# A change to a kernel

A Trainium2 kernel in raw Bass. Each change is traced through the code before it is run; then its result is given, and at the end why.

## The inputs

From the reference program:

~~~python
D_MODEL = 2048
BATCH = 1
SEQ = 256
DEPTH = 1
DIFF_HEADS = 8
DIFF_D = 64
NSA_HEADS = 8
NSA_KV = 2
NSA_GROUP = NSA_HEADS // NSA_KV
NSA_DK = 128
NSA_DV = 128
CMP_LEN = 32
CMP_STRIDE = 16
CMP_HIDDEN = 256
SLC_LEN = 64
SLC_TOPK = 16
WINDOW = 512
N_BUCKETS = 32
MAX_DISTANCE = 128
D_FF = 5632
CONV_W = 3
Q_BLOCK = 128
EPS = 1e-6
NEG = -1e30
FORCE = 1e30
TINY = 1e-30
DIFF_QK = DIFF_HEADS * 2 * DIFF_D
DIFF_V = DIFF_HEADS * 2 * DIFF_D
NSA_Q = NSA_HEADS * NSA_DK
NSA_K = NSA_KV * NSA_DK
NSA_V = NSA_KV * NSA_DV
N_GATES = NSA_HEADS * 3
SPLIT_SIZES = (DIFF_QK, DIFF_QK, DIFF_V, NSA_Q, NSA_K, NSA_V, NSA_K, NSA_V, NSA_K, NSA_V, N_GATES)
IN_COLS = 2 * DIFF_QK + DIFF_V + NSA_Q + 3 * (NSA_K + NSA_V) + N_GATES
MIX_WIDTH = DIFF_HEADS * 2 * DIFF_D + NSA_HEADS * NSA_DV
ATTN_WIDTH = D_MODEL // 2
HEAD_DIM = 64
N_Q_HEADS = ATTN_WIDTH // HEAD_DIM
N_KV_HEADS = 2
GROUP = N_Q_HEADS // N_KV_HEADS
KV_WIDTH = N_KV_HEADS * HEAD_DIM
WINDOW_2 = 128
BLOCK = 128
def setup_inputs(seed=0):
    out = dict(first_inputs(seed))
    for name, value in second_inputs(seed + 1).items():
        if name != "x":
            out[name + "_2"] = value
    return out
def setup_inputs(seed=0):
    import zlib
    import numpy as np
    out = dict(_drawn_inputs(seed))
    spreads = {}
    factors = {'lambda_q2': 8.0,
     'cmp_pos_k': 8.0,
     'conv_b': 5.884,
     'rnn_lb_logits_2': 8.0,
     'rnn_norm_gain_2': 3.908}
    for name, (base, spread) in spreads.items():
        noise = np.random.default_rng([zlib.crc32(name.encode()), seed]).standard_normal(out[name].shape)
        drawn = base * np.exp(spread * noise) if base else spread * noise
        out[name] = __import__('jax').numpy.asarray(drawn.astype(out[name].dtype))
    for name, factor in factors.items():
        out[name] = (out[name] * factor).astype(out[name].dtype)
    return out
~~~

## The kernel

This version passes the check below. Parts that the changes do not touch are left out, as marked.

~~~python
import math
import numpy as np
import concourse.bass as bass
from concourse import mybir
from contextlib import ExitStack
F32 = mybir.dt.float32
F32R = mybir.dt.float32r
ALU = mybir.AluOpType
ACT = mybir.ActivationFunctionType
AX = mybir.AxisListType
P = 128
D = 2048
S = 256
TT = S // P
# ... lines 15 to 17 left out
TINY = 1e-30
HD = 8
HN = 8
NKV = 2
GATES = HN * 3
NB_BUCKETS = 32
CMP_LEN, CMP_STRIDE, HID = 32, 16, 256
NC = (S - CMP_LEN) // CMP_STRIDE + 1
LAM_INIT = 0.8 - 0.6 * math.exp(0.0)
C_DQ, C_DK, C_DV, C_NQ = 0, 1024, 2048, 3072
C_KC, C_VC, C_KS, C_VS, C_KW, C_VW, C_G = 4096, 4352, 4608, 4864, 5120, 5376, 5632
# ... lines 29 to 32 left out
C_QA, C_KA, C_VA, C_QR, C_FR, C_IR, C_GR = 0, 1024, 1152, 1280, 2304, 3328, 4352
IN2 = 5376
SK = 384
LEVELS = (64, 32, 16, 8, 4, 2, 1)
STAGES = 8
SPLITS = 4
TILE = 1024
NW = 512
TC = TILE // NW
FW = 256
FC = TILE // FW
FT = 2 * KC // FC
class Gemm:
    def __init__(self, kind, first, blocks, tiles, acc=0):
        self.kind, self.first, self.blocks, self.tiles, self.acc = kind, first, blocks, tiles, acc
# ... lines 48 to 53 left out
    for name, kind, blocks, tiles in order:
# ... lines 55 to 93 left out
    for n, ln in enumerate(LEVELS):
# ... lines 95 to 106 left out
def build(nc, w, out, scratch):
    G = plan()
    ctx = ExitStack()
    sems = {}
    def ev(name):
        if name not in sems:
            sems[name] = ctx.enter_context(nc.semaphore(name))
        return sems[name]
    with ctx:
        def sb(name, shape, dt=F32, on=ctx):
            return on.enter_context(nc.sbuf_tensor(name, shape, dt))
        stage = sb("stage", [P, STAGES, TILE])
# ... lines 119 to 121 left out
        ident = sb("ident", [P, P])
# ... lines 123 to 135 left out
        QT = sb("QT", [P, 32, S], F32, mixer1)
        proj = sb("proj", [P, TT, IN1], F32, mixer1)
        bias = sb("bias", [P, 16, SK], F32, mixer1)
        work = sb("work", [P, 3072], F32, mixer1)
        gates = sb("gates", [P, TT, GATES], F32, mixer1)
        mixer1.close()
        scores = work[:, 0:4 * SK].rearrange("p (a m k) -> p a m k", a=2, m=2)
        probs = work[:, 4 * SK:6 * SK].rearrange("p (a k) -> p a k", a=2)
        probsT = work[:, 6 * SK:8 * SK].rearrange("p (a k) -> p a k", a=2)
# ... lines 145 to 149 left out
        hot = work[0:NB_BUCKETS, 1024:1024 + SK]
        flip = work[:, 1536:1664]
        urow = work[0:16, 2048:2048 + SK]
        blocks = grow[:, 0:2 * CMP_LEN * NKV * NC].rearrange("p (v l g c) -> p v l g c", v=2, l=CMP_LEN, g=NKV)
        w2 = proj[:, 0, C_KC:C_KC + 512].rearrange("p (v a n) -> p v a n", v=2, a=2)
        hid = proj[:, 1, C_KC:C_KC + 4 * 2 * NC].rearrange("p (v a c) -> p v a c", v=2, a=2)
        kcT = proj[:, 1, C_KC + 128:C_KC + 128 + 2 * NC]
        vc = proj[0:NC, 1, C_KC + 192:C_KC + 192 + NKV * P].rearrange("p (g d) -> p g d", g=NKV)
# ... lines 158 to 164 stand in the diff
        far = sb("far", [P, SK], F32, mixer2)
        scores2 = sb("scores2", [P, 2, SK], F32, mixer2)
        probsT2 = sb("probsT2", [P, 2, SK], F32, mixer2)
        sinks = sb("sinks", [P, 2, HA], F32, mixer2)
        sums = sb("sums", [P, 9, P], F32, mixer2)
# ... lines 170 to 195 left out
        PS = ctx.enter_context(nc.psum_tensor("PS", [P, 8, 512], F32))
        ln = {"dve": 0, "act": 0, "pool": 0}
        def then(eng, name, ins):
            ln[name] += 1
            ins.then_inc(ev("self_" + name), 1)
            eng.wait_ge(ev("self_" + name), ln[name])
        GAIN = {"n1": 0, "n2": 16, "n3": 32, "n4": 48, "attn": 64, "subln": 72, "rnn": 73, "one": 74}
        C_LB = 76
        def gain_of(turn, c):
            if turn == "mix1":
                at = GAIN["subln"] if c < HD else GAIN["one"]
            elif turn == "mix2":
                at = GAIN["attn"] + c if c < 8 else GAIN["rnn"]
            else:
                at = GAIN[turn] + c
            return cols[:, at:at + 1]
        def src_of(turn, t, c):
            if turn == "mix1":
                at = C_DQ + c * P if c < HD else C_NQ + (c - HD) * P
                return proj[:, t, at:at + P]
            if turn == "mix2":
                at = C_QA + c * P if c < 8 else C_IR + (c - 8) * P
# ... lines 218 to 229 left out
        def used(n):
            return n + SPLITS
# ... lines 232 to 261 left out
        def _(sp):
            def tile_in(slot, n, src, dst):
                sp.wait_ge(ev("lo_done"), n + 1)
                sp.dma_start(dst, src).then_inc(ev(f"landed{slot}"), 16)
# ... lines 266 to 281 left out
            def feat(name):
                m, c0, other, step = UP[name]
                with sp.Fori(0, G[name].blocks) as i:
                    for j in range(FT):
                        q, kh = j // (FT // 2), j % (FT // 2)
                        src = m[kh * FC * P:(kh + 1) * FC * P, bass.ds(i * step + (c0 + q * other), FW)]
# ... lines 288 to 290 left out
            for j in range(G["cmp"].tiles):
                m = (w["cmp_k_w1"], w["cmp_v_w1"])[j // 8][0]
                r = (j % 8) * FC * P
                tile_in(j % STAGES, G["cmp"].first + j, m[r:r + FC * P, :].rearrange("(c p) n -> p c n", p=P),
                        stage[:, j % STAGES, :].rearrange("p (c n) -> p c n", c=FC))
# ... lines 296 to 311 left out
        def _(pool):
# ... lines 313 to 315 left out
            pool.dma_start(ident[:, :], w["ident"]).then_inc(ev("ident_in"), 16)
# ... lines 317 to 322 left out
            pool.dma_start(vecs[0:CMP_LEN, 1, :], w["cmp_pos_k"][0]).then_inc(ev("vecs_in"), 16)
            pool.dma_start(vecs[CMP_LEN:2 * CMP_LEN, 1, :], w["cmp_pos_v"][0]).then_inc(ev("vecs_in"), 16)
# ... lines 325 to 327 left out
            for j, nm in enumerate(("lambda_q1", "lambda_q2", "lambda_k1", "lambda_k2")):
                pool.dma_start(lamv[:, j, :], w[nm][0:1, :].broadcast_to((P, 64))).then_inc(ev("lam_in"), 16)
# ... lines 330 to 332 left out
            pool.wait_ge(ev("scratch_out"), 16)
            pool.dma_start(hankel, bass.AP(scratch.tensor, 0, [[1, P], [SK, 16], [1, S]])).then_inc(ev("hankel_in"), 16)
            pool.wait_ge(ev("half_set"), 1)
            def inv_sqrt(n, dst, src, k):
# ... lines 337 to 348 stand in the diff
                    for a in range(2):
# ... lines 350 to 356 stand in the diff
            inv_sqrt(4, small[:, 4:6], small[:, 2:4], 2)
            pool.wait_ge(ev("g_lo"), 1 + 22)
            pool.dma_start(grow[:, :], w["post_ffn_norm"][0:1, :].broadcast_to((P, D))).then_inc(ev("grow_in"), 16)
            inv_sqrt(5, small[:, 4:6], small[:, 2:4], 2)
            pool.wait_ge(ev("resid"), 4)
            pool.dma_start(grow[:, :], w["mix_post_gain_2"][0:1, :].broadcast_to((P, D))).then_inc(ev("grow_in"), 16)
            pool.dma_start(far[:, :], w["far"]).then_inc(ev("mix2_in"), 16)
            pool.dma_start(sinks[:, 0, :], w["attn_sinks_2"][0:1, :].broadcast_to((P, HA))).then_inc(ev("mix2_in"), 16)
# ... lines 365 to 368 left out
            for n in range(HR * TT):
# ... lines 370 to 372 left out
                if t == 0:
                    if h >= 1:
                        pool.wait_ge(ev("cross_mm"), h)
                    pool.tensor_tensor(kcross[:, :], fac[:, 7, :], key, ALU.mult).then_inc(ev("kcross_done"), 1)
                if n >= 1:
                    pool.wait_ge(ev("att_mm"), n)
                many = key.rearrange("p (o t) -> p o t", o=1).broadcast_to((P, 7, P))
                pool.tensor_tensor(kf[:, 0:7, :], fac[:, 0:7, :], many, ALU.mult).then_inc(ev("kf"), 1)
            inv_sqrt(7, small[:, 4:6], small[:, 2:4], 2)
            inv_sqrt(8, hstat[:, 2, :], hstat[:, 1, :], 16)
            inv_sqrt(9, small[:, 4:6], small[:, 2:4], 2)
            inv_sqrt(10, small[:, 4:6], small[:, 2:4], 2)
            pool.wait_ge(ev("g_lo"), 1 + 22 + 16)
# ... lines 386 to 391 stand in the diff
            squares = [PS[:, 4 * t:4 * t + 4, :].rearrange("p b n -> p (b n)") for t in range(TT)]
            def tok(name, dst):
                g = G[name]
                def tile(i, b, j, n):
                    s = b * g.tiles + j
                    wd = TC * (width(name, b) if i is None else NW)
                    act.wait_ge(ev("tile_used"), used(n - SPLITS + 1))
                    act.wait_ge(ev(f"landed{s % STAGES}"), turn_at(name, i, s))
                    nc.scalar.activation(whi[:, s % SPLITS, 0:wd], stage[:, s % STAGES, 0:wd], ACT.Copy)\
                        .then_inc(ev("hi_done"), 1)
                def take(i, b):
                    col, nb, bank, wd = place(name, i, b)
                    act.wait_ge(ev("tile_used"), used((nb + 1) * g.tiles + g.first))
# ... lines 405 to 409 left out
                if dst is not None:
                    act.wait_ge(ev("acc_free"), 2 + g.acc + g.blocks)
# ... lines 412 to 420 left out
            def feat(name, conv):
                g = G[name]
                gT = gT1 if conv else gT2
                def tiles(i, js):
                    for j in js:
                        act.wait_ge(ev("tile_used"), used(i * FT + (g.first + j - SPLITS + 1)))
                        act.wait_ge(ev(f"landed{j}"), i * 16 + (g.first // STAGES + 1) * 16)
                        nc.scalar.activation(whi[:, j % SPLITS, :], stage[:, j, :], ACT.Copy).then_inc(ev("hi_done"), 1)
                def low_sums(i, s):
                    act.wait_ge(ev("tile_used"), used(i * FT + (g.first + FT)))
                    nc.scalar.activation(lowsum, PS[:, 4 * s:4 * s + 4, S:2 * S], ACT.Copy).then_inc(ev("low_out"), 1)
# ... lines 432 to 440 left out
                def high_parts(i):
                    if conv:
                        act.wait_ge(ev("conv_done"), i + (g.acc + 1))
                        nc.scalar.activation(lowsum[:, 0:2, :], post[:, 0:2, :], ACT.Gelu_apprx_tanh).then_inc(ev("gelu"), 1)
# ... lines 445 to 447 left out
                    nc.scalar.activation(gT[:, span(i * k, k), 0:S], post[:, 0:k, :], ACT.Copy).then_inc(ev("g_hi"), 1)
# ... lines 449 to 464 left out
                if conv:
                    first_tap(g.blocks - 1)
                high_parts(g.blocks - 1)
            act.sem_inc(ev("begun"), 1)
            act.wait_ge(ev("x_in"), 16)
            sum_squares(x, yacc)
            split_turned("n1")
            act.wait_ge(ev("lam_dot"), 1)
# ... lines 473 to 496 stand in the diff
                        for q, (lo, hi) in enumerate(((0, P), (P, SK))):
                            last = nc.scalar.activation(scores[:, s % 2, m, lo:hi], scores[:, s % 2, m, lo:hi], ACT.Exp,
                                                        bias=stat[:, s % 2, 2 * m + q:2 * m + q + 1],
                                                        accum_out=stat[:, s % 2, 4 + 2 * m + q:5 + 2 * m + q])
                    last.then_inc(ev("exp1"), 1)
                if s >= 2:
# ... lines 503 to 509 stand in the diff
                last = nc.scalar.activation(work[:, n * P:(n + 1) * P], proj[:, t, C_DQ + h * P:C_DQ + (h + 1) * P], ACT.Square,
                                            accum_out=hstat[:, 0, n:n + 1])
            last.then_inc(ev("hssq"), 1)
            split_turned("mix1")
# ... lines 514 to 522 left out
            act.wait_ge(ev("acc_free"), 2 + G["down1b"].acc + 4)
# ... lines 524 to 540 left out
            for n in range(4):
                act.wait_ge(ev("logf_mm"), n + 1)
                nc.scalar.activation(logf[:, n // 2, 4 * (n % 2):4 * (n % 2) + 4, :].rearrange("p a b -> p (a b)"),
                                     PS[:, n, :], ACT.Copy).then_inc(ev("logf_out"), 1)
            for s in range(HA + 2):
# ... lines 546 to 552 left out
                if s >= 2:
# ... lines 554 to 556 left out
                    nc.scalar.activation(probsT2[:, s % 2, :], PS[:, 2 + s % 2, 0:SK], ACT.Copy).then_inc(ev("pt_out2"), 1)
            def cross_out(h):
# ... lines 559 to 561 left out
                nc.scalar.activation(crossT[:, :], PS[:, 4, 0:P], ACT.Copy).then_inc(ev("cross_out"), 1)
# ... lines 563 to 569 left out
            for n in range(NR + 2):
                if n < NR:
# ... lines 572 to 575 left out
                    nc.scalar.activation(fac.rearrange("p a b -> p (a b)"), PS[:, 0:2, :].rearrange("p a b -> p (a b)"),
                                         ACT.Exp).then_inc(ev("fac"), 1)
# ... lines 578 to 600 left out
        def _(dve):
# ... lines 602 to 611 left out
                    dve.wait_ge(ev("tile_used"), used((nb + 1) * g.tiles + g.first))
# ... lines 613 to 617 left out
            def feat(name, conv):
                g = G[name]
                gT = gT1 if conv else gT2
                def tiles(i, js):
# ... lines 622 to 650 left out
                def low_parts(i):
                    k = 2 if conv else 4
                    dve.wait_ge(ev("g_hi"), i + (g.acc + 1))
                    nc.vector.tensor_tensor(gT[:, span(i * k, k), S:2 * S], post[:, 0:k, :],
                                            gT[:, span(i * k, k), 0:S].bitcast(F32), ALU.subtract).then_inc(ev("g_lo"), 1)
# ... lines 656 to 676 left out
            def mean_square(k, src, dst, count, ready, n):
                dve.wait_ge(ev(ready), n)
                nc.vector.tensor_scalar(dst, src, 1.0 / count, EPS, ALU.mult, ALU.add).then_inc(ev("var"), 1)
# ... lines 680 to 685 left out
            def split_turned(turn):
                for c in range(KC):
                    dve.wait_ge(ev("acthi_" + turn), c // 2 * 2 + 2)
                    nc.vector.scalar_tensor_tensor(actT[:, c, S:2 * S], PS[:, c // 2, (c % 2) * S:(c % 2 + 1) * S],
                                                   gain_of(turn, c), actT[:, c, 0:S].bitcast(F32),
                                                   ALU.mult, ALU.subtract).then_inc(ev("actlo_" + turn), 1)
            def residual(k, n, gain):
# ... lines 693 to 695 left out
                for t in range(TT):
                    then(dve, "dve", nc.vector.scalar_tensor_tensor(yacc[:, t, :], yacc[:, t, :], small[:, 4 + t:5 + t],
                                                                    grow[:, :], ALU.mult, ALU.mult))
                    nc.vector.tensor_tensor(x[:, t, :], x[:, t, :], yacc[:, t, :], ALU.add).then_inc(ev("resid"), 1)
            def me(ins):
                then(dve, "dve", ins)
            dve.sem_inc(ev("lo_done"), STAGES)
            dve.sem_inc(ev("acc_free"), 2)
            dve.sem_inc(ev("pre_done"), 2)
            dve.sem_inc(ev("g_lo"), 1)
            dve.wait_ge(ev("urow_mm"), 1)
            nc.vector.memset(urow[:, S:SK], NEG).then_inc(ev("urow"), 1)
            nc.vector.tensor_copy(urow[:, 0:S], PS[0:16, 5, 0:S]).then_inc(ev("urow"), 1)
# ... lines 709 to 720 left out
            nc.vector.tensor_reduce(small[:, 8:10], lamv[:, 0:2, :], AX.X, ALU.add).then_inc(ev("lam_dot"), 1)
# ... lines 722 to 728 left out
            for t in range(TT):
                nc.vector.tensor_scalar(yacc[:, t, :], x[:, t, :], small[:, 4 + t:5 + t], None, ALU.mult)\
                    .then_inc(ev("normed"), 1)
            split_turned("n1")
            dve.wait_ge(ev("early_exp"), 1)
            me(nc.vector.tensor_tensor(small[:, 12:13], small[:, 11:12], small[:, 10:11], ALU.subtract))
            me(nc.vector.tensor_scalar(small[:, 12:13], small[:, 12:13], LAM_INIT, None, ALU.subtract))
            me(nc.vector.tensor_tensor(lbs[:, 32:40], lbs[:, 16:24], lbs[:, 24:32], ALU.add))
            me(nc.vector.reciprocal(lbs[:, 32:40], lbs[:, 32:40]))
# ... lines 738 to 788 stand in the diff
                    dve.wait_ge(ev("pt_mm1"), s - 1)
                head = s if s < HD else HD + (s - HD) // 2
                maps = 2 if s < HD else 1
                b = bias[:, head:head + 1, :].broadcast_to((P, maps, SK))
                me(nc.vector.tensor_tensor(scores[:, s % 2, 0:maps, :], PS[:, 2 * (s % 2):2 * (s % 2) + maps, 0:SK], b, ALU.add))
                nm = stat[:, s % 2, 0:4].rearrange("p (m q) -> p m q", q=2)
                nc.vector.tensor_reduce(nm[:, 0:maps, 0], scores[:, s % 2, 0:maps, 0:P], AX.X, ALU.max, negate=True)
                nc.vector.tensor_reduce(nm[:, 0:maps, 1], scores[:, s % 2, 0:maps, P:SK], AX.X, ALU.max, negate=True)\
                    .then_inc(ev("max1"), 1)
            def weigh(s):
# ... lines 799 to 802 left out
                if s < HD:
# ... lines 804 to 810 left out
                    for q, (lo, hi) in enumerate(((0, P), (P, SK))):
                        last = nc.vector.scalar_tensor_tensor(probs[:, s % 2, lo:hi], scores[:, s % 2, 1, lo:hi],
                                                              st[:, 10 + q:11 + q], probs[:, s % 2, lo:hi],
                                                              ALU.mult, ALU.add)
                    last.then_inc(ev("probs1"), 1)
                else:
                    r = s - HD
                    g = gates[:, :, :].rearrange("p t (h b) -> p h t b", b=3)[:, r // 2, :, 1 + r % 2]
# ... lines 819 to 838 stand in the diff
                    take_out(s - 3)
            mean_square(0, hstat[:, 0, :], hstat[:, 1, :], P, "hssq", 1)
            dve.wait_ge(ev("rstd"), 2)
            r = hstat[:, 2, :].rearrange("p (h t o) -> p h t o", t=TT, o=1)
            for t in range(TT):
                o = proj[:, t, C_DQ:C_DQ + HD * P].rearrange("p (h d) -> p h d", h=HD)
                nc.vector.tensor_tensor(o, o, r[:, :, t, :].broadcast_to((P, HD, P)), ALU.mult).then_inc(ev("mixed1"), 1)
            split_turned("mix1")
            tok("out1", False)
            residual(2, 3, 1)
            me(nc.vector.memset(pre[:, :, 0:2], 0.0))
# ... lines 850 to 854 left out
            dve.wait_ge(ev("acc_free"), 2 + G["down1b"].acc)
# ... lines 856 to 860 left out
            dve.wait_ge(ev("acc_free"), 2 + G["in2"].acc + G["in2"].blocks)
            for v in range(NKV):
                src = proj2[:, :, C_KA + v * 64:C_KA + (v + 1) * 64]
# ... lines 864 to 866 left out
            for m, n in enumerate(TURN2):
                if m % 2:
                    dve.wait_ge(ev("qt2_mm"), m + 1)
                    nc.vector.tensor_scalar(QT2[:, 2 * n:2 * n + 2, :].rearrange("p c s -> p (c s)"), PS[:, m % 8, :],
                                            64 ** -0.5 if n < 4 else 1.0, None, ALU.mult).then_inc(ev("qt2_d"), 1)
# ... lines 872 to 879 left out
            nc.vector.tensor_tensor(gr, gr, sig_g, ALU.mult).then_inc(ev("f_done"), 1)
            dve.wait_ge(ev("ln_done"), 1)
            nc.vector.tensor_scalar(QT2[:, 24:32, :], QT2[:, 24:32, :], -1.0, 1.0, ALU.mult, ALU.add).then_inc(ev("key_done"), 1)
# ... lines 883 to 914 left out
            for n in range(NR + 1):
                if n < NR:
# ... lines 917 to 921 left out
                    nc.vector.tensor_tensor(qf, fac, q, ALU.mult).then_inc(ev("qf"), 1)
# ... lines 923 to 950 left out
            dve.wait_ge(ev("acc_free"), 2 + G["down2b"].acc)
# ... lines 952 to 954 left out
        def _(pe):
            def tok(name, lhs, first=0):
                g, pairs = G[name], PAIRS[name]
                T = g.tiles
                def one(i, b, base):
                    _, nb, bank, wd = place(name, i, b)
                    pe.wait_ge(ev("acc_free"), nb + (g.acc + 1))
                    for j in range(T):
                        s = (b * T + j) % SPLITS
                        pe.wait_ge(ev("lo_done"), base + (j + 1 + STAGES))
# ... lines 965 to 973 left out
                        last.then_inc(ev("tile_used"), 1)
# ... lines 975 to 980 left out
            def feat(name):
                g = G[name]
                with pe.Fori(0, g.blocks // 2) as r:
                    for s in range(2):
                        i = r * 2 + s
                        pe.wait_ge(ev("pre_done"), i + (g.acc + 1))
                        for j in range(FT):
                            pe.wait_ge(ev("lo_done"), i * FT + (g.first + j + 1 + STAGES))
                            for c in range(FC):
                                k = j % (FT // 2) * FC + c
                                for f in range(2):
                                    o = PS[:, 4 * s + 2 * (j // (FT // 2)) + f, :]
                                    at = slice(c * FW + f * P, c * FW + (f + 1) * P)
# ... lines 994 to 996 left out
                            last.then_inc(ev("tile_used"), 1)
            def turn(name, ready, n):
                pe.wait_ge(ev(ready), n)
                for c in range(KC):
                    for t in range(TT):
                        at = (c % 2) * S + t * P
# ... lines 1003 to 1007 left out
            pe.sem_inc(ev("tile_used"), SPLITS)
            pe.wait_ge(ev("tab_in"), 32)
            nc.tensor.matmul(PS[0:16, 5, 0:SK], tab, hot, start=True, stop=True).then_inc(ev("urow_mm"), 1)
# ... lines 1011 to 1023 left out
                                 start=True, stop=True).then_inc(ev("bias_mm"), 1)
            pe.wait_ge(ev("bias_done"), 8)
            turn("n1", "normed", 2)
            acts("n1")
            tok("in1", actT)
# ... lines 1029 to 1089 stand in the diff
                h, kind = (s - HD) // 2, (s - HD) % 2
                g = h // (HN // NKV)
                return [(QT[:, 16 + h, :], QT[:, 28 + 2 * kind + g, :])], (C_VS, C_VW)[kind] + g * P
            for s in range(NBR + 3):
                if s < NBR:
                    if s >= 2:
                        pe.wait_ge(ev("max1"), s - 1)
                    for m, (q, k) in enumerate(branch(s)[0]):
# ... lines 1098 to 1119 stand in the diff
                        .then_inc(ev("pv_mm1"), 1)
            pe.wait_ge(ev("o_out1"), NBR)
            turn("mix1", "mixed1", 2)
            acts("mix1")
            tok("out1", actT)
# ... lines 1125 to 1129 left out
            pe.wait_ge(ev("acc_free"), 2 + G["down1a"].acc + 4)
# ... lines 1131 to 1136 left out
            pe.wait_ge(ev("acc_free"), 2 + G["in2"].acc + G["in2"].blocks)
            pe.wait_ge(ev("kdup"), 1)
            for m, n in enumerate(TURN2):
                if m >= 8:
                    pe.wait_ge(ev("qt2_d" if m % 2 else "qt2_a"), (m - 8) // 2 + 1)
                for c in range(2):
                    for t in range(TT):
                        if n == 4:
                            src = kdup[:, t, c, :, :].rearrange("p u d -> p (u d)")
                        else:
                            at = C_QA + (2 * n + c) * P if n < 4 else C_QR + (2 * n + c - 16) * P
                            src = proj2[:, t, at:at + P]
# ... lines 1149 to 1160 left out
            for s in range(HA + 3):
                if s < HA:
# ... lines 1163 to 1167 left out
                    nc.tensor.matmul(PS[:, s % 2, P:SK], q[:, P:S], k[:, 0:S], start=True, stop=True).then_inc(ev("log_mm2"), 1)
# ... lines 1169 to 1176 left out
                if s >= 3:
# ... lines 1178 to 1182 left out
                    pt, o = probsT2[:, r % 2, :], PS[:, 6 + r % 2, :]
# ... lines 1184 to 1264 left out
~~~

## The check

Each version is built for the chip and then run in the instruction-level simulator with its race detector on. The run must end, and the outputs must be finite and agree with the reference within bounds. A version can fail by a data race, a semaphore race, a deadlock, NaN or inf, wrong values, a read of memory that it has not written, or a refusal by the build. The simulator fills memory that was never written with NaN and refuses most reads of bytes that still belong to an earlier tile.

## Change 1, to the kernel above

~~~diff
--- before.py
+++ after.py
@@ -158,7 +158,7 @@
         pcs = proj[:, 0, C_DK:C_DK + HN * TT * NC].rearrange("p (h t c) -> p h t c", h=HN, t=TT)
         keepc = proj[:, 0, C_DK + 256:C_DK + 256 + 2 * TT * NC].rearrange("p (a t c) -> p a t c", a=2, t=TT)
         cst = proj[:, 0, C_DK + 384:C_DK + 384 + 3 * HN * TT].rearrange("p (a h t) -> p a h t", a=3, h=HN)
-        pcT = work[0:NC, 0:2048].rearrange("p (n q) -> p n q", n=HN * TT)
+        pcT = probs[0:NC, :, 0:P]
         mixer2 = ExitStack()
         QT2 = sb("QT2", [P, 32, S], F32, mixer2)
         proj2 = sb("proj2", [P, TT, IN2], F32, mixer2)
@@ -337,12 +337,10 @@
                 pool.wait_ge(ev("var"), n)
                 pool.tensor_tensor(dst, src, half[:, 0:1].broadcast_to((P, k)), ALU.pow).then_inc(ev("rstd"), 1)
             inv_sqrt(1, small[:, 4:6], small[:, 2:4], 2)
-            pool.wait_ge(ev("qt_a"), 8)
-            pool.wait_ge(ev("qt_d"), 8)
+            pool.wait_ge(ev("qt_a"), 1)
+            pool.wait_ge(ev("qt_d"), 1)
             for j, nm in enumerate(("cmp_k_w2", "cmp_v_w2")):
                 pool.dma_start(w2[:, j, :, :], w[nm][0].rearrange("(a p) n -> p a n", p=P)).then_inc(ev("w2_in"), 16)
-            pool.dma_start(keepc[:, 0, :, :], w["cmp_keep"]).then_inc(ev("keep_in"), 16)
-            pool.dma_start(keepc[:, 1, :, :], w["cmp_drop"]).then_inc(ev("keep_in"), 16)
             pool.wait_ge(ev("cols"), 1)
             for v in range(2):
                 for g in range(NKV):
@@ -350,7 +348,11 @@
                         src = QT[:, 24 + 2 * v + g, 16 * a:16 * a + 16 * NC].rearrange("p (c b) -> p b c", b=16)
                         add = posT[:, v, 16 * a:16 * a + 16].rearrange("p (b o) -> p b o", o=1).broadcast_to((P, 16, NC))
                         pool.tensor_tensor(blocks[:, v, 16 * a:16 * a + 16, g, :], src, add, ALU.add).then_inc(ev("blocks_done"), 1)
-            pool.wait_ge(ev("hid_mm"), 2)
+            pool.wait_ge(ev("qt_a"), 8)
+            pool.wait_ge(ev("qt_d"), 8)
+            pool.dma_start(keepc[:, 0, :, :], w["cmp_keep"]).then_inc(ev("keep_in"), 16)
+            pool.dma_start(keepc[:, 1, :, :], w["cmp_drop"]).then_inc(ev("keep_in"), 16)
+            pool.wait_ge(ev("tile_used"), used(G["cmp"].first + G["cmp"].tiles))
             pool.dma_start(grow[:, :], w["post_mix_norm"][0:1, :].broadcast_to((P, D))).then_inc(ev("grow_in"), 16)
             inv_sqrt(2, hstat[:, 2, :], hstat[:, 1, :], 16)
             inv_sqrt(3, small[:, 4:6], small[:, 2:4], 2)
@@ -386,6 +388,9 @@
             pool.dma_start(grow[:, :], w["mlp_post_gain_2"][0:1, :].broadcast_to((P, D))).then_inc(ev("grow_in"), 16)
             inv_sqrt(11, small[:, 4:6], small[:, 2:4], 2)
         NBR = HD + 2 * HN
+        def bank_of(first, r):
+            return first if r <= HD else first + 2 * (r % 2)
+        TURN1 = [12, 13] + list(range(12)) + [14, 15]
         TURN2 = [0, 1, 2, 3, 4, 8, 9, 10, 11, 12, 13, 14, 15]
         @block.scalar
         def _(act):
@@ -473,24 +478,25 @@
             nc.scalar.activation(small[:, 10:12], small[:, 8:10], ACT.Exp)
             nc.scalar.activation(lbs[:, 16:32], lbs[:, 0:16], ACT.Exp).then_inc(ev("early_exp"), 1)
             tok("in1", proj)
-            for n in range(0, 16, 2):
-                act.wait_ge(ev("qt_mm"), n + 1)
+            for m in range(0, 16, 2):
+                n = TURN1[m]
+                act.wait_ge(ev("qt_mm"), m + 1)
                 root = 64 ** -0.5 if n < 4 else P ** -0.5 if 8 <= n < 12 else 1.0
-                nc.scalar.activation(QT[:, 2 * n:2 * n + 2, :].rearrange("p c s -> p (c s)"), PS[:, n % 8, :], ACT.Copy,
+                nc.scalar.activation(QT[:, 2 * n:2 * n + 2, :].rearrange("p c s -> p (c s)"), PS[:, m % 8, :], ACT.Copy,
                                      scale=root).then_inc(ev("qt_a"), 1)
             nc.scalar.activation(gates[:, :, :], proj[:, :, C_G:C_G + GATES], ACT.Sigmoid).then_inc(ev("gates_done"), 1)
-            for v in range(2):
-                act.wait_ge(ev("hid_mm"), v + 1)
-                nc.scalar.activation(hid[:, v, :, :], PS[:, 2 * v:2 * v + 2, 0:2 * NC], ACT.Gelu_apprx_tanh).then_inc(ev("hid_done"), 1)
-            act.wait_ge(ev("tile_used"), used(G["cmp"].first + G["cmp"].tiles))
-            act.sem_inc(ev("hi_done"), G["cmp"].tiles)
-            act.wait_ge(ev("cmp_shift"), 1)
-            nc.scalar.activation(pcs, pcs, ACT.Exp).then_inc(ev("cmp_exp"), 1)
-            for n in range(4):
-                act.wait_ge(ev("pct_mm"), n + 1)
-                nc.scalar.activation(pcT[:, 4 * n:4 * n + 4, :].rearrange("p a b -> p (a b)"), PS[0:NC, n, :], ACT.Copy)\
-                    .then_inc(ev("pct_out"), 1)
+            def compress(s):
+                if s in (4, 8):
+                    v = s // 4 - 1
+                    act.wait_ge(ev("tile_used"), used(G["cmp"].first + STAGES * (v + 1)))
+                    nc.scalar.activation(hid[:, v, :, :], PS[:, 6:8, 0:2 * NC], ACT.Gelu_apprx_tanh).then_inc(ev("hid_done"), 1)
+                if s == 8:
+                    act.sem_inc(ev("hi_done"), G["cmp"].tiles)
+                if s == 10:
+                    act.wait_ge(ev("cmp_shift"), 1)
+                    nc.scalar.activation(pcs, pcs, ACT.Exp).then_inc(ev("cmp_exp"), 1)
             for s in range(NBR + 2):
+                compress(s)
                 if s < NBR:
                     act.wait_ge(ev("max1"), s + 1)
                     for m in range(2 if s < HD else 1):
@@ -503,7 +509,10 @@
                     act.wait_ge(ev("pt_mm1"), s - 1)
                     if s >= 4:
                         act.wait_ge(ev("pv_mm1"), s - 3)
-                    nc.scalar.activation(probsT[:, s % 2, :], PS[:, 4 + s % 2, 0:SK], ACT.Copy).then_inc(ev("pt_out1"), 1)
+                    last = nc.scalar.activation(probsT[:, s % 2, :], PS[:, bank_of(4, s - 2), 0:SK], ACT.Copy)
+                    if s - 2 >= HD:
+                        last = nc.scalar.activation(pcT[:, s % 2, :], PS[0:NC, bank_of(4, s - 2), SK:SK + P], ACT.Copy)
+                    last.then_inc(ev("pt_out1"), 1)
             act.wait_ge(ev("o_out1"), NBR)
             for n in range(HD * TT):
                 h, t = n // TT, n % TT
@@ -738,51 +747,44 @@
             me(nc.vector.tensor_tensor(lbs[:, 32:40], lbs[:, 16:24], lbs[:, 32:40], ALU.mult))
             me(nc.vector.tensor_scalar(lbs[:, 40:48], lbs[:, 32:40], -1.0, 1.0, ALU.mult, ALU.add))
             tok("in1", False)
-            for n in range(1, 16, 2):
-                dve.wait_ge(ev("qt_mm"), n + 1)
+            for m in range(1, 16, 2):
+                n = TURN1[m]
+                dve.wait_ge(ev("qt_mm"), m + 1)
                 root = 64 ** -0.5 if n < 4 else P ** -0.5 if 8 <= n < 12 else 1.0
-                nc.vector.tensor_scalar(QT[:, 2 * n:2 * n + 2, :].rearrange("p c s -> p (c s)"), PS[:, n % 8, :], root, None,
+                nc.vector.tensor_scalar(QT[:, 2 * n:2 * n + 2, :].rearrange("p c s -> p (c s)"), PS[:, m % 8, :], root, None,
                                         ALU.mult).then_inc(ev("qt_d"), 1)
-            for j in range(G["cmp"].tiles):
-                dve.wait_ge(ev("tile_used"), used(G["cmp"].first + j + 1))
-                dve.sem_inc(ev("lo_done"), 1)
-            dve.wait_ge(ev("kc_mm"), 1)
-            nc.vector.tensor_copy(kcT, PS[:, 4, 0:2 * NC])
-            nc.vector.tensor_copy(vc, PS[0:NC, 5, 0:NKV * P].rearrange("p (g d) -> p g d", g=NKV)).then_inc(ev("kc_out"), 1)
-            dve.wait_ge(ev("keep_in"), 32)
-            dve.wait_ge(ev("gates_done"), 1)
-            dve.wait_ge(ev("cmp_mm"), 1)
-            every = PS[:, 6, 0:256].rearrange("p (h t c) -> p h t c", h=HN, t=TT)[:, :, :, 0:NC]
-            for t in range(TT):
-                keep_t = keepc[:, 0, t, :].rearrange("p (o c) -> p o c", o=1).broadcast_to((P, HN, NC))
-                last = nc.vector.tensor_tensor(pcs[:, :, t, :], every[:, :, t, :], keep_t, ALU.mult)
-            me(last)
-            for t in range(TT):
-                drop_t = keepc[:, 1, t, :].rearrange("p (o c) -> p o c", o=1).broadcast_to((P, HN, NC))
-                last = nc.vector.tensor_tensor(pcs[:, :, t, :], pcs[:, :, t, :], drop_t, ALU.add)
-            me(last)
             flat_h = cst.rearrange("p a h t -> p a (h t)")
             flat_p = pcs.rearrange("p h t c -> p (h t) c")
             def wide(k):
                 return flat_h[:, k, :].rearrange("p (n o) -> p n o", o=1).broadcast_to((P, HN * TT, NC))
-            me(nc.vector.tensor_reduce(flat_h[:, 0, :], flat_p, AX.X, ALU.max))
-            nc.vector.tensor_tensor(flat_p, flat_p, wide(0), ALU.subtract).then_inc(ev("cmp_shift"), 1)
-            dve.wait_ge(ev("cmp_exp"), 1)
-            for t in range(TT):
-                keep_t = keepc[:, 0, t, :].rearrange("p (o c) -> p o c", o=1).broadcast_to((P, HN, NC))
-                last = nc.vector.tensor_tensor(pcs[:, :, t, :], pcs[:, :, t, :], keep_t, ALU.mult)
-            me(last)
-            me(nc.vector.tensor_reduce(flat_h[:, 1, :], flat_p, AX.X, ALU.add))
-            me(nc.vector.tensor_scalar(flat_h[:, 1, :], flat_h[:, 1, :], TINY, None, ALU.max))
-            me(nc.vector.reciprocal(flat_h[:, 1, :], flat_h[:, 1, :]))
-            gate0 = gates[:, :, :].rearrange("p t (h b) -> p h t b", b=3)[:, :, :, 0]
-            me(nc.vector.tensor_tensor(cst[:, 2, :, :], cst[:, 1, :, :], gate0, ALU.mult))
-            nc.vector.tensor_tensor(flat_p, flat_p, wide(2), ALU.mult).then_inc(ev("cmp_probs"), 1)
-            for h in range(HN):
-                dve.wait_ge(ev("cmp_pv"), h // 2 + 1)
-                o = PS[:, 4 + h // 2, (h % 2) * S:(h % 2 + 1) * S].rearrange("p (t d) -> p t d", t=TT)
-                last = nc.vector.tensor_copy(proj[:, :, C_NQ + h * P:C_NQ + (h + 1) * P], o)
-            last.then_inc(ev("cmp_out"), 1)
+            def masked(src, k, op):
+                for t in range(TT):
+                    mask = keepc[:, k, t, :].rearrange("p (o c) -> p o c", o=1).broadcast_to((P, HN, NC))
+                    last = nc.vector.tensor_tensor(pcs[:, :, t, :], src[:, :, t, :], mask, op)
+                me(last)
+            def compress_first(s):
+                if s == 9:
+                    dve.wait_ge(ev("kc_mm"), 1)
+                    nc.vector.tensor_copy(kcT, PS[:, 7, 0:2 * NC])
+                    nc.vector.tensor_copy(vc, PS[0:NC, 7, 2 * P:4 * P].rearrange("p (g d) -> p g d", g=NKV)).then_inc(ev("kc_out"), 1)
+                if s == 10:
+                    dve.wait_ge(ev("keep_in"), 32)
+                    dve.wait_ge(ev("cmp_mm"), 1)
+                    masked(PS[:, 7, 0:256].rearrange("p (h t c) -> p h t c", h=HN, t=TT)[:, :, :, 0:NC], 0, ALU.mult)
+                    masked(pcs, 1, ALU.add)
+                    me(nc.vector.tensor_reduce(flat_h[:, 0, :], flat_p, AX.X, ALU.max))
+                    nc.vector.tensor_tensor(flat_p, flat_p, wide(0), ALU.subtract).then_inc(ev("cmp_shift"), 1)
+            def compress_then(s):
+                if s == 10:
+                    dve.wait_ge(ev("cmp_exp"), 1)
+                    dve.wait_ge(ev("gates_done"), 1)
+                    masked(pcs, 0, ALU.mult)
+                    me(nc.vector.tensor_reduce(flat_h[:, 1, :], flat_p, AX.X, ALU.add))
+                    me(nc.vector.tensor_scalar(flat_h[:, 1, :], flat_h[:, 1, :], TINY, None, ALU.max))
+                    me(nc.vector.reciprocal(flat_h[:, 1, :], flat_h[:, 1, :]))
+                    gate0 = gates[:, :, :].rearrange("p t (h b) -> p h t b", b=3)[:, :, :, 0]
+                    me(nc.vector.tensor_tensor(cst[:, 2, :, :], cst[:, 1, :, :], gate0, ALU.mult))
+                    nc.vector.tensor_tensor(flat_p, flat_p, wide(2), ALU.mult).then_inc(ev("cmp_probs"), 1)
             def front(s):
                 dve.wait_ge(ev("log_mm1"), s + 1)
                 if s >= 2:
@@ -819,20 +821,30 @@
                     nc.vector.tensor_tensor(weights[:, s % 4, :], st[:, 8:10], g, ALU.mult).then_inc(ev("probs1"), 1)
             def take_out(s):
                 dve.wait_ge(ev("pv_mm1"), s + 1)
-                o = PS[:, 6 + s % 2, 0:S].rearrange("p (t d) -> p t d", t=TT)
+                o = PS[:, bank_of(5, s), 0:3 * P].rearrange("p (t d) -> p t d", t=3)
                 if s < HD:
-                    nc.vector.tensor_copy(proj[:, :, C_DQ + s * P:C_DQ + (s + 1) * P], o).then_inc(ev("o_out1"), 1)
+                    nc.vector.tensor_copy(proj[:, :, C_DQ + s * P:C_DQ + (s + 1) * P], o[:, 0:TT, :]).then_inc(ev("o_out1"), 1)
                     return
-                h = (s - HD) // 2
-                for t in range(TT):
-                    at = proj[:, t, C_NQ + h * P:C_NQ + (h + 1) * P]
-                    last = nc.vector.scalar_tensor_tensor(at, o[:, t, :], weights[:, s % 4, t:t + 1], at, ALU.mult, ALU.add)
-                last.then_inc(ev("o_out1"), 1)
+                h, mine = (s - HD) // 2, (s - HD) % 2
+                at = [proj[:, t, C_NQ + h * P:C_NQ + (h + 1) * P] for t in range(TT)]
+                wt = weights[:, s % 4, :]
+                ln["dve"] += 1
+                if mine == 0:
+                    nc.vector.tensor_copy(at[0], o[:, 2, :]).then_inc(ev("self_dve"), 1)
+                    nc.vector.tensor_scalar(at[1], o[:, 1, :], wt[:, 1:2], None, ALU.mult)
+                else:
+                    nc.vector.tensor_tensor(at[1], o[:, 2, :], at[1], ALU.add).then_inc(ev("self_dve"), 1)
+                    nc.vector.scalar_tensor_tensor(at[0], o[:, 0, :], wt[:, 0:1], at[0], ALU.mult, ALU.add)
+                dve.wait_ge(ev("self_dve"), ln["dve"])
+                nc.vector.scalar_tensor_tensor(at[mine], o[:, mine, :], wt[:, mine:mine + 1], at[mine], ALU.mult, ALU.add)\
+                    .then_inc(ev("o_out1"), 1)
                 dve.wait_ge(ev("o_out1"), s + 1)
             weights = small[:, 16:24].rearrange("p (s t) -> p s t", s=4)
             for s in range(NBR + 3):
+                compress_first(s)
                 if s < NBR:
                     front(s)
+                compress_then(s)
                 if 1 <= s <= NBR:
                     weigh(s - 1)
                 if s >= 3:
@@ -1029,61 +1041,57 @@
             pe.wait_ge(ev("acc_free"), 2 + G["in1"].blocks)
             COLS = ([C_DQ + c * P for c in range(8)] + [C_DK + c * P for c in range(8)] + [C_NQ + c * P for c in range(8)]
                     + [c0 + g * P for c0 in (C_KC, C_VC, C_KS, C_KW) for g in range(NKV)])
-            for n in range(16):
-                if n >= 8:
-                    pe.wait_ge(ev("qt_d" if n % 2 else "qt_a"), (n - 8) // 2 + 1)
+            for m, n in enumerate(TURN1):
+                if m >= 8:
+                    pe.wait_ge(ev("qt_d" if m % 2 else "qt_a"), (m - 8) // 2 + 1)
                 for c in range(2):
                     for t in range(TT):
                         at = COLS[2 * n + c]
-                        last = nc.tensor.transpose(PS[:, n % 8, c * S + t * P:c * S + (t + 1) * P],
+                        last = nc.tensor.transpose(PS[:, m % 8, c * S + t * P:c * S + (t + 1) * P],
                                                    proj[:, t, at:at + P], ident[:, :])
                 last.then_inc(ev("qt_mm"), 1)
             pe.wait_ge(ev("qt_a"), 8)
             pe.wait_ge(ev("qt_d"), 8)
-            for v in range(2):
-                pe.wait_ge(ev("blocks_done"), 4 * (v + 1))
-                for j in range(STAGES):
-                    n = G["cmp"].first + STAGES * v + j
-                    pe.wait_ge(ev(f"landed{j}"), 16 * (n // STAGES + 1))
-                    for l in range(FC):
+            def compress(s):
+                g = G["cmp"]
+                if 1 <= s <= g.tiles // 2:
+                    pe.wait_ge(ev("tile_used"), used(g.first + 2 * s))
+                    pe.sem_inc(ev("lo_done"), 2)
+                if s < g.tiles // 2:
+                    v = s // 4
+                    pe.wait_ge(ev("blocks_done"), 4 * (v + 1))
+                    if v:
+                        pe.wait_ge(ev("hid_done"), 1)
+                    for j in (2 * s, 2 * s + 1):
+                        pe.wait_ge(ev(f"landed{j % STAGES}"), 16 * ((g.first + j) // STAGES + 1))
+                        for l in range(FC):
+                            k = FC * (j % STAGES) + l
+                            for a in range(2):
+                                at = stage[:, j % STAGES, l * HID + a * P:l * HID + (a + 1) * P]
+                                last = nc.tensor.matmul(PS[:, 6 + a, 0:2 * NC], at,
+                                                        blocks[:, v, k, :, :].rearrange("p g c -> p (g c)"),
+                                                        start=k == 0, stop=k == CMP_LEN - 1)
+                        last.then_inc(ev("tile_used"), 1)
+                if s == 8:
+                    pe.wait_ge(ev("w2_in"), 32)
+                    pe.wait_ge(ev("hid_done"), 2)
+                    for a in range(2):
+                        nc.tensor.matmul(PS[:, 7, 0:2 * NC], w2[:, 0, a, :], hid[:, 0, a, :], start=a == 0, stop=a == 1)
+                    for g in range(NKV):
                         for a in range(2):
-                            k = FC * j + l
-                            last = nc.tensor.matmul(PS[:, 2 * v + a, 0:2 * NC], stage[:, j, l * HID + a * P:l * HID + (a + 1) * P],
-                                                    blocks[:, v, k, :, :].rearrange("p g c -> p (g c)"),
-                                                    start=k == 0, stop=k == CMP_LEN - 1)
-                    last.then_inc(ev("tile_used"), 1)
-                pe.wait_ge(ev("tile_used"), used(n + 1))
-                pe.sem_inc(ev("hid_mm"), 1)
-            pe.wait_ge(ev("w2_in"), 32)
-            pe.wait_ge(ev("hid_done"), 1)
-            for a in range(2):
-                nc.tensor.matmul(PS[:, 4, 0:2 * NC], w2[:, 0, a, :], hid[:, 0, a, :], start=a == 0, stop=a == 1)
-            pe.wait_ge(ev("hid_done"), 2)
-            for g in range(NKV):
-                for a in range(2):
-                    last = nc.tensor.matmul(PS[0:NC, 5, g * P:(g + 1) * P], hid[:, 1, a, g * NC:(g + 1) * NC], w2[:, 1, a, :],
-                                            start=a == 0, stop=a == 1)
-            last.then_inc(ev("kc_mm"), 1)
-            pe.wait_ge(ev("kc_out"), 1)
-            for n in range(HN * TT):
-                h, t = n // TT, n % TT
-                g = h // (HN // NKV)
-                last = nc.tensor.matmul(PS[:, 6, n * 16:n * 16 + NC], QT[:, 16 + h, t * P:(t + 1) * P],
-                                        kcT[:, g * NC:(g + 1) * NC], start=True, stop=True)
-            last.then_inc(ev("cmp_mm"), 1)
-            pe.wait_ge(ev("cmp_probs"), 1)
-            for n in range(HN * TT):
-                last = nc.tensor.transpose(PS[0:NC, n // 4, (n % 4) * P:(n % 4 + 1) * P], pcs[:, n // TT, n % TT, :], ident[:, :])
-                if n % 4 == 3:
-                    last.then_inc(ev("pct_mm"), 1)
-            for n in range(HN * TT):
-                h = n // TT
-                pe.wait_ge(ev("pct_out"), n // 4 + 1)
-                last = nc.tensor.matmul(PS[:, 4 + n // 4, (n % 4) * P:(n % 4 + 1) * P], pcT[:, n, :], vc[:, h // (HN // NKV), :],
-                                        start=True, stop=True)
-                if n % 4 == 3:
-                    last.then_inc(ev("cmp_pv"), 1)
-            pe.wait_ge(ev("cmp_out"), 1)
+                            last = nc.tensor.matmul(PS[0:NC, 7, (2 + g) * P:(3 + g) * P], hid[:, 1, a, g * NC:(g + 1) * NC],
+                                                    w2[:, 1, a, :], start=a == 0, stop=a == 1)
+                    last.then_inc(ev("kc_mm"), 1)
+                if s == 9:
+                    pe.wait_ge(ev("kc_out"), 1)
+                    for n in range(HN * TT):
+                        h, t = n // TT, n % TT
+                        g = h // (HN // NKV)
+                        last = nc.tensor.matmul(PS[:, 7, n * 16:n * 16 + NC], QT[:, 16 + h, t * P:(t + 1) * P],
+                                                kcT[:, g * NC:(g + 1) * NC], start=True, stop=True)
+                    last.then_inc(ev("cmp_mm"), 1)
+                if s == 10:
+                    pe.wait_ge(ev("cmp_probs"), 1)
             def branch(s):
                 if s < HD:
                     return [(QT[64 * m:64 * m + 64, s, :], QT[64 * m:64 * m + 64, 8 + s, :]) for m in range(2)], C_DV + s * P
@@ -1098,22 +1106,27 @@
                         nc.tensor.matmul(PS[:, 2 * (s % 2) + m, 0:P], q[:, 0:P], k[:, 0:P], start=True, stop=True)
                         last = nc.tensor.matmul(PS[:, 2 * (s % 2) + m, P:SK], q[:, P:S], k[:, 0:S], start=True, stop=True)
                     last.then_inc(ev("log_mm1"), 1)
+                compress(s)
                 if 2 <= s < NBR + 2:
                     r = s - 2
                     pe.wait_ge(ev("probs1"), r + 1)
-                    if r >= 2:
-                        pe.wait_ge(ev("pt_out1"), r - 1)
+                    if r >= 1:
+                        pe.wait_ge(ev("pt_out1"), r if r <= HD else r - 1)
                     src = probs[:, r % 2, :] if r < HD else scores[:, r % 2, 0, :]
                     for b in range(3):
-                        last = nc.tensor.transpose(PS[:, 4 + r % 2, b * P:(b + 1) * P], src[:, b * P:(b + 1) * P], ident[:, :])
+                        last = nc.tensor.transpose(PS[:, bank_of(4, r), b * P:(b + 1) * P], src[:, b * P:(b + 1) * P], ident[:, :])
+                    if r >= HD:
+                        last = nc.tensor.transpose(PS[0:NC, bank_of(4, r), SK:SK + P], pcs[:, (r - HD) // 2, (r - HD) % 2, :], ident[:, :])
                     last.then_inc(ev("pt_mm1"), 1)
                 if s >= 3:
                     r = s - 3
                     pe.wait_ge(ev("pt_out1"), r + 1)
-                    if r >= 2:
-                        pe.wait_ge(ev("o_out1"), r - 1)
+                    if r >= 1:
+                        pe.wait_ge(ev("o_out1"), r if r <= HD else r - 1)
                     v = branch(r)[1]
-                    pt, o = probsT[:, r % 2, :], PS[:, 6 + r % 2, :]
+                    pt, o = probsT[:, r % 2, :], PS[:, bank_of(5, r), :]
+                    if r >= HD:
+                        nc.tensor.matmul(o[:, 2 * P:3 * P], pcT[:, r % 2, :], vc[:, (r - HD) // HN, :], start=True, stop=True)
                     nc.tensor.matmul(o[:, 0:P], pt[:, 0:P], proj[:, 0, v:v + P], start=True, stop=True)
                     nc.tensor.matmul(o[:, P:2 * P], pt[:, P:2 * P], proj[:, 0, v:v + P], start=True, stop=False)
                     nc.tensor.matmul(o[:, P:2 * P], pt[:, 2 * P:3 * P], proj[:, 1, v:v + P], start=False, stop=True)\
~~~

### Trace

1. Inventory, in the diff's order.
   - `pcT` moves from `work[0:NC, 0:2048]` to `probs[0:NC, :, 0:P]`.
   - Pool: the `w2` DMA now waits for `qt_a`/`qt_d` of 1. The `keepc` DMAs move below the `blocks` adds and wait for 8. The wait on `hid_mm` becomes one on `tile_used`.
   - New names are `bank_of` and `TURN1`.
   - ScalarE: QT evacuation follows `TURN1`. A `compress(s)` runs at the top of each branch trip. A `pcT` copy joins `pt_out1`.
   - VectorE: the compression work splits into `compress_first` (s = 9, 10) and `compress_then` (s = 10), around `front(s)`. `take_out` handles three blocks.
   - TensorE: `TURN1` order. A `compress(s)` sits between the logits and the transposes of each trip. `lo_done` is now raised by TensorE. Banks 4/5, then also 6/7, are used through `bank_of`.

2. Early `w2` load: does it overwrite columns still to be transposed? `w2` is `proj[:, 0, 4096:4608]`. `TURN1[0]` = 12 and `TURN1[1]` = 13 cover `C_KC` and `C_VC`, both token halves. `qt_a` = 1 follows m = 0 and `qt_d` = 1 follows m = 1, so both sets of transposes are done. The same two counts cover QT 24..27, which the `blocks` adds read. `keepc` lies in the `C_DK` columns and waits for 8 and 8. The `grow` reload waits for all 16 cmp tiles, so `blocks` has been consumed.

3. QT banks: `m % 8` is used by the writer and by both evacuators. TensorE at m >= 8 waits for `(m - 8) // 2 + 1` of the matching parity, which is the evacuation of m - 8. The banks agree.

4. Stage slots: do the `lo_done` counts still add up? TensorE `compress(s)` for s = 1..8 waits for `used(first + 2s)` and adds 2, giving 16 in all, as the removed VectorE loop did. `hi_done` gets its 16 from ScalarE at s = 8. The later VectorE increments come only after the branch loop, so the increments are ordered.

5. Hidden layer, trips 0 to 8.
   - TensorE trips 0..3 fill banks 6 and 7 for v = 0. Trip 4 waits for `hid_done` 1.
   - ScalarE raises that at the top of its trip 4, after its trip 3, whose latest need is `pt_mm1` 2 from TensorE trip 3. There is no cycle.
   - At s = 8 TensorE waits for `hid_done` 2. ScalarE raises it at the top of trip 8 once tiles 14 and 15 are used (TensorE trip 7). No cycle there either.
   - `kc_mm` comes at TensorE trip 8. VectorE trip 9 copies and raises `kc_out`. TensorE trip 9 issues its logits, waits for `kc_out`, and raises `cmp_mm`.

6. Trip 10, the densest trip. The VectorE order is `compress_first(10)`, `front(10)`, `compress_then(10)`. The TensorE order is logits 10, `compress(10)`, then the transposes of r = 8.
   - `compress_first(10)` needs `keep_in` 32 and `cmp_mm` 1, both reachable. It ends by raising `cmp_shift`.
   - ScalarE trip 10 meets `cmp_shift` and raises `cmp_exp`, since its trip 9 needs only `max1` 10, `pt_mm1` 8 and `pv_mm1` 6.
   - `front(10)` first waits for `log_mm1` 11. TensorE raises that before its `compress(10)`.
   - `front(10)` then executes `dve.wait_ge(ev("pt_mm1"), s - 1)`, a wait for 9.

7. Who raises `pt_mm1` to 9? TensorE raises it once per r, with r = s - 2, so it is 1 after trip 2 and 8 after trip 9 (r = 7). ScalarE's wait `pt_mm1 >= s - 1` for r = s - 2 uses the same numbering, so no offset is hidden in it. The ninth increment belongs to r = 8, in TensorE trip 10, below `compress(s)`.

8. What does TensorE trip 10 do before that? `compress(10)` executes `pe.wait_ge(ev("cmp_probs"), 1)`. The only increment of `cmp_probs` is the last line of `compress_then(10)` on VectorE, issued after `front(10)`. The waits close a ring:
   - VectorE in `front(10)` waits for `pt_mm1` 9, which TensorE raises after its `cmp_probs` wait.
   - TensorE waits for `cmp_probs` 1, which VectorE raises after its `pt_mm1` wait.

   Could either pass by reordering? Each wait sits in its engine's instruction stream ahead of the work that would raise the other semaphore. The Trainium skill, in its PSUM material, gives VectorE a strict FIFO queue. The TensorE page lets only weight loads move ahead of matmuls in flight, and keeps matmuls, transposes among them, in program order. Nothing moves past either wait.

9. Is the `front` wait live for s = 10? Its guard is `if s >= 2`, and NBR = 8 + 16 = 24, so `front(10)` runs. For s = 9 the same wait asks for 8, raised in TensorE trip 9 after `compress(9)`. That one needs `kc_out`, which `compress_first(9)` raises ahead of `front(9)`. So trip 9 passes and trip 10 is the first stop. The loop is a Python `range`, so these counts are fixed and independent of timing.

10. Could ScalarE supply anything to break the ring? ScalarE trip 10 finishes `cmp_exp`, then waits for `max1` 11, which `front(10)` raises after its blocked wait. It stops as well.

11. Remaining places, briefly.
    - `pcT` slot 0 aliases `probs` slot 0, last transposed at r = 6. Slot 1 was last transposed at r = 7, in TensorE trip 9. ScalarE writes `pcT` only from its trip 10 on, after `pt_mm1` 9. Lines 799 to 802 of `weigh` are left out, but the visible transposes for r >= HD read `scores`.
    - `bank_of` gives r = 8 banks 4 and 5, r = 9 banks 6 and 7, r = 10 banks 4 and 5. The waits `r if r <= HD else r - 1` cover the previous user of each.
    - In the pv bank the only accumulating pair, `o[:, P:2P]`, comes last with nothing between its two matmuls, so no later `start` clears its bits midway.
    - In `take_out`, `mine` = 0 seeds `at[0]` from the compressed block and `at[1]` from the weighted block. `mine` = 1 adds the other compressed block. The sums are complete, and the `self_dve` and `o_out1` waits cover the read-after-writes.
    - `vc[:, (r - HD) // HN, :]` equals h // 4 with h = (r - HD) // 2.

12. Weighing. Banks, aliases, arithmetic and semaphore totals hold where printed. One fault remains, and it is certain on every schedule: in trip 10 VectorE waits for a transpose that TensorE issues only after the softmax result which VectorE itself computes later. No earlier race, unwritten read or build refusal shows in the printed lines. The forecast is a deadlock at the tenth branch trip.

Verdict before the run: it deadlocks (chance of passing: 3 in 100).

### Result

The version deadlocked.

~~~text
DeadlockException: Deadlock detected!
simulate(): machine quiescent with 15 timeline(s) still parked — deadlock:
  Core 0: PE waits for DVE, DVE waits for PE.
  The program has branches, so an instruction said to be still to come may never run.
  Core 0: PE is stuck at I-9116 (EventSemaphore, just before kernel.py:1117): cmp_probs (Sem206) is 0 and must be >= 1. DVE I-5599 (TensorTensor, kernel.py:787) would add 1, but comes 10 instructions after I-5582, where DVE is stuck.
  Core 0: DVE is stuck at I-5582 (TensorTensor, kernel.py:795): pt_mm1 (Sem150) 
~~~

## Trying a fix

Steps 6 to 8 found this ring. PE stuck before line 1117 on `cmp_probs` 0 is TensorE's `compress(10)`; DVE stuck at line 795 on `pt_mm1` is `front(10)`, ten instructions ahead of line 787. The message is cut at `pt_mm1`. The scores-slot wait must stay, so `compress_then` must precede `front`.

~~~diff
--- before.py
+++ after.py
@@ -843,7 +843,7 @@
             for s in range(NBR + 3):
                 compress_first(s)
+                compress_then(s)
                 if s < NBR:
                     front(s)
-                compress_then(s)
                 if 1 <= s <= NBR:
                     weigh(s - 1)
~~~

ScalarE reaches `cmp_exp` in trip 10 with only `max1` 10, `pt_mm1` 8 and `pv_mm1` 6 behind it, so VectorE can raise `cmp_probs` before `front(10)`. TensorE then issues the r = 8 transposes and raises `pt_mm1` to 9. No count changes, and `ln` follows program order. The remaining risk is a race that the stop hid, such as the later `gates_done` wait or `pcT` over `probs`; the printed order appears to cover both. Chance of passing: 87 in 100.

The patched version passed the check.

The run confirms that the ring is gone and that no race shows in the patched order; it was not run on a chip. The patch cures the fault. The forecast's "with only" leaves out `cmp_shift`, which ScalarE also awaits in trip 10. Its "must precede" is too strong as well: TensorE could instead transpose `scores` and raise `pt_mm1` before its `cmp_probs` wait. Both ScalarE copies of r = 8 read the bank that the `pcs` transpose writes, so they would then have to be ordered against that transpose, for instance by a wait for a further count raised after it.

## Why change 1 failed

The deciding rule comes from the code: two engines must not each hold, behind a wait of their own, the increment that the other's wait needs. In the original kernel the `front` wait was harmless, since the whole compression ran before the branch loop. A chip would hang too; the Trainium skill's hang page, "Debugging Trainium Hangs", lists unsatisfiable semaphore waits as a cause.

The trace in hindsight. The forecast before the first run was right, and steps 6 to 8 decided it. Step 9 correctly showed that trip 9 passes.

Step 12 is false in "at the tenth branch trip": the loop starts at s = 0, so s = 10 is the eleventh trip.

The failing run settled nothing about the bank, alias and arithmetic checks of step 11, since it stopped before those lines finished. The patched version leaves those lines as they were and passed, which bears the checks out in its order, the part of `weigh` in lines 799 to 802 included, which step 11 had to leave open.

To carry over. When work is moved into a software-pipelined loop with a wait in one engine's trip, list every wait which the producing engine meets before its increment, in that trip and the trips before it, and check that none needs, directly or through another engine, an increment placed below the moved wait.
